# A change to a kernel

A Trainium2 kernel in raw Bass. Each change is traced through the code before it is run; then its result is given, and at the end why.

## The inputs

From the reference program:

~~~python
D_MODEL = 1024
BATCH = 1
SEQ = 1024
DEPTH = 1
DA_HEADS = 4
DA_HEAD_DIM = 64
DA_V_DIM = 2 * DA_HEAD_DIM
GLA_HEADS = 4
GLA_DK = 64
GLA_DV = 128
GLA_GATE_RANK = 16
GLA_TAU = 16.0
GLA_CHUNK = 64
MEM_LEN = 256
XA_HEADS = 4
XA_HEAD_DIM = 128
N_BRANCH = 3
PEER_HEADS = 8
PEER_N_KEYS = 128
PEER_N_EXPERTS = PEER_N_KEYS * PEER_N_KEYS
PEER_QDIM = 256
PEER_TOPK = 16
PEER_TOKEN_BLOCK = 128
Q_BLOCK = 128
RMS_EPS = 1e-6
D_IN_PROJ = (3 * DA_HEADS * 2 * DA_HEAD_DIM + 2 * GLA_HEADS * GLA_DK + 2 * GLA_HEADS * GLA_DV + GLA_GATE_RANK + XA_HEADS * XA_HEAD_DIM + N_BRANCH * D_MODEL)
kernel_name = "hybrid_diffattn_gla_memxattn_peer"
_drawn_inputs = setup_inputs
def setup_inputs(seed: int = 0) -> dict:
    key = jax.random.key(seed)
    ks = iter(jax.random.split(key, 32))
    L, D = DEPTH, D_MODEL
    f32 = jnp.float32
    def nrm(shape, scale):
        return jax.random.normal(next(ks), shape, f32) * scale
    def gain(shape):
        return 1.0 + 0.02 * jax.random.normal(next(ks), shape, f32)
    da_w = DA_HEADS * DA_V_DIM
    gla_w = GLA_HEADS * GLA_DV
    xa_w = XA_HEADS * XA_HEAD_DIM
    return {
        'x': nrm((BATCH, SEQ, D), 1.0),
        'mem': nrm((BATCH, MEM_LEN, D), 1.0),
        'mix_norm_w': gain((L, D)),
        'w_in': nrm((L, D, D_IN_PROJ), D ** -0.5),
        'da_q_norm_w': gain((L, DA_HEAD_DIM)),
        'da_k_norm_w': gain((L, DA_HEAD_DIM)),
        'da_lambda': nrm((L, 4, DA_HEAD_DIM), 0.1),
        'da_out_norm_w': gain((L, DA_V_DIM)),
        'gla_w_gate': nrm((L, GLA_GATE_RANK, GLA_HEADS * GLA_DK), GLA_GATE_RANK ** -0.5),
        'gla_b_gate': nrm((L, GLA_HEADS * GLA_DK), 0.01),
        'gla_out_norm_w': gain((L, GLA_DV)),
        'mem_norm_w': gain((L, D)),
        'w_mem_kv': nrm((L, D, 2 * xa_w), D ** -0.5),
        'xa_q_norm_w': gain((L, XA_HEAD_DIM)),
        'xa_k_norm_w': gain((L, XA_HEAD_DIM)),
        'w_br_da': nrm((L, da_w, D), da_w ** -0.5),
        'w_br_gla': nrm((L, gla_w, D), gla_w ** -0.5),
        'w_br_xa': nrm((L, xa_w, D), xa_w ** -0.5),
        'w_out': nrm((L, D, D), D ** -0.5),
        'ffn_norm_w': gain((L, D)),
        'peer_w_q': nrm((L, D, PEER_HEADS * PEER_QDIM), D ** -0.5),
        'peer_sub_keys': nrm((L, 2, PEER_N_KEYS, PEER_QDIM // 2), (PEER_QDIM // 2) ** -0.5),
        'peer_u': nrm((L, PEER_N_EXPERTS, D), D ** -0.5),
        'peer_v': nrm((L, PEER_N_EXPERTS, D), 0.1),
    }
def setup_inputs(seed=0):
    import zlib
    import numpy as np
    out = dict(_drawn_inputs(seed))
    spreads = {}
    factors = {'mix_norm_w': 3.014,
     'da_q_norm_w': 7.815,
     'da_k_norm_w': 6.785,
     'da_out_norm_w': 49.592,
     'gla_b_gate': 21.89,
     'gla_out_norm_w': 20.088,
     'mem_norm_w': 8.0,
     'xa_q_norm_w': 8.0,
     'xa_k_norm_w': 8.0,
     'ffn_norm_w': 58.279}
    for name, (base, spread) in spreads.items():
        noise = np.random.default_rng([zlib.crc32(name.encode()), seed]).standard_normal(out[name].shape)
        drawn = base * np.exp(spread * noise) if base else spread * noise
        out[name] = jnp.asarray(drawn.astype(out[name].dtype))
    for name, factor in factors.items():
        out[name] = (out[name] * factor).astype(out[name].dtype)
    return out
~~~

## The kernel

This version passes the check below. Parts that the changes do not touch are left out, as marked.

~~~python
from contextlib import ExitStack
import numpy as np
import concourse.bass as bass
from concourse import mybir
F32 = mybir.dt.float32
U32 = mybir.dt.uint32
ALU = mybir.AluOpType
ACT = mybir.ActivationFunctionType
AX = mybir.AxisListType.X
P = 128
HP = 64
D = 1024
SEQ = 1024
KC = D // P
NT = 2
T = NT * P
STEPS = SEQ // T
EPS = 1e-6
DA_H, DA_D, DA_V = 4, 64, 128
GL_H, GL_K, GL_V, GL_R, GL_TAU = 4, 64, 128, 16, 16.0
CH = 64
SUB = 16
CLAMP = 60.0 * GL_TAU
XA_H, XA_D = 4, 128
HEADS, NKEY, TOPK = 8, 128, 16
# ... lines 26 to 32 left out
C_GQK, C_GV, C_GR, C_GG = 1536, 2048, 2560, 3072
C_XQ, C_GATE = 3088, 3600
HALF = 512
# ... lines 36 to 49 left out
def units():
    return [(t, h) for t in range(NT) for h in range(DA_H)]
# ... lines 52 to 61 stand in the diff
        out += [("S", n, u, 0), ("S", n, u, 1)]
        if u:
            out += [("WT", n, u - 1), ("OV", n, u - 1)]
    out += [("WT", n, last), ("OV", n, last)]
    out += [("GQK", n), ("GV", n), ("KD", n)] + [("AT", n, t) for t in range(NT)]
    for c in range(T // CH):
        out += [("GO", n, c), ("SU", n, c)]
    out += [("GR", n), ("OT", n, 0), ("OT", n, 1)]
    for hf in range(2):
        for b in range(3):
            out += [("GATE", n, hf, b), ("BR", n, hf, b)]
    out += [("WO", n, 0), ("WO", n, 1)] + [("X2T", n, t) for t in range(NT)]
    out += [("WQ", n, 0), ("WQ", n, 1), ("SC", n, 0), ("WQ", n, 2), ("SC", n, 1)]
    if n < STEPS:
        out += [("XT", n + 1, 0), ("XT", n + 1, 1)]
    out += [("WQ", n, 3), ("SC", n, 2), ("SC", n, 3)]
    ranks = [[("R", n, t, i) for i in range(RANKS)] for t in range(NT)]
    if n < STEPS:
        f = front(n + 1)
# ... lines 81 to 87 stand in the diff
W_WIDTH = 1024
def need(kind, at, job, how):
    W_BLOCKS.extend((kind, at, job, (how, i)) for i in range(W_PARTS[how]))
for _nb in range(2):
    need("mkv", _nb * HALF, (("MK", 0), ("MV", 0))[_nb], "rows")
for _n in range(1, STEPS + 1):
# ... lines 94 to 104 stand in the diff
    for _j in range(4):
        need("wq", _j * HALF, ("WQ", _n, _j), "cols")
    if _n < STEPS:
        for _job, _at in (("K", C_DAK), ("V", C_DAV), ("Q", C_DAQ)):
            need("in", _at, (_job, _n + 1), "rows")
W_SLOTS = 5
# ... lines 111 to 113 left out
for _kind, _at, _, _part in W_BLOCKS:
# ... lines 115 to 119 left out
        parts = W_PARTS[how]
# ... lines 121 to 128 left out
PAIRS = NB // 2
DIAGS, QS = 3, 4
# ... lines 131 to 143 left out
    slot, before, use, had = [], [], [], {}
# ... lines 145 to 153 left out
        before.append(had[i][0] if i in had else None)
# ... lines 155 to 174 left out
        count = NT * PAIRS if m + 1 < STEPS else LAST_RANK
# ... lines 176 to 184 left out
    def upto(self, job, share=1.0):
# ... lines 186 to 193 left out
def build(nc, a):
    with ExitStack() as ctx:
        def sb(name, shape, dt=F32):
            return ctx.enter_context(nc.sbuf_tensor(name, shape, dt))
        def sem(name):
            return ctx.enter_context(nc.semaphore(name))
        consts = sb("consts", [P, K_END])
        ident = consts[:, K_ID:K_TRI]
# ... lines 202 to 206 left out
        eps = sb("eps", [P, 1])
        w_cols = sb("w_cols", [P, 2, KC])
# ... lines 209 to 213 left out
        w_xq = sb("w_xq", [P, XA_D])
        w_xk = sb("w_xk", [P, XA_D])
        lam = sb("lam", [P, 4])
# ... lines 217 to 223 left out
        xs = sb("xs", [P, NT, D])
        xnT = sb("xnT", [P, KC, T])
# ... lines 226 to 229 left out
        st2 = sb("st2", [P, 8])
# ... lines 231 to 240 left out
        arena = sb("arena", [P, AREA])
        def parts(x, *shape):
            names = "abcd"[:len(shape)]
            if len(shape) == 1:
                return x
            return x.rearrange(f"p ({' '.join(names)}) -> p {' '.join(names)}", **{c: s for c, s in zip(names[1:], shape[1:])})
# ... lines 247 to 256 left out
        rows = [rowbuf[:, i, :] for i in range(ROWS)]
# ... lines 258 to 264 left out
        xq = area(3584, NT, XA_H, XA_D)
# ... lines 266 to 278 left out
        kdT = area(0, NT, 2, P)
# ... lines 280 to 285 stand in the diff
        tmp = area(3072, 4, T)
# ... lines 287 to 298 left out
        bank = [ctx.enter_context(nc.psum_tensor(f"bank{i}", [P, 1024], F32)) for i in range(NBANK)]
# ... lines 300 to 306 stand in the diff
        x1_out = sem("x1_out")
# ... lines 308 to 313 left out
        const_ready = sem("const_ready")
        lam_exp = sem("lam_exp")
        norm_sq = sem("norm_sq")
        norm_rs = sem("norm_rs")
        xhat_ready = sem("xhat_ready")
# ... lines 319 to 322 left out
        sig_ready = sem("sig_ready")
# ... lines 324 to 328 left out
        state_zero = sem("state_zero")
# ... lines 330 to 349 left out
        def claim(eng, job):
            b, n = PLACE[job]
            if n:
# ... lines 353 to 358 stand in the diff
            b, n = PLACE[job]
            return bank_free[b], n + 1
        def free_sem(job):
            return bank_free[PLACE[job][0]]
        def view(job, *shape):
            return parts(bank[PLACE[job][0]][:, 0:int(np.prod(shape))], *shape)
        def w_slot(job, part=0):
            i = W_AT[job, part]
            k = {"rows": 2, "cols": KC, "two": 4}[W_BLOCKS[i][3][0]]
            return parts(W[:, i % W_SLOTS, :], k, W_WIDTH // k), w_in[i % W_SLOTS], 16 * (i // W_SLOTS + 1)
        def norm_no(what, n):
# ... lines 370 to 376 stand in the diff
            (lam_in[:, :], a["lam"].partition_broadcast(P)),
# ... lines 378 to 381 left out
        N_CONST = 16 * len(CONST_LOADS)
        x_tiles = a["x"].rearrange("(g p) d -> g p d", p=P)
        mem_tiles = a["mem"].rearrange("(g p) d -> g p d", p=P)
        y_tiles = a["y"].rearrange("(g p) d -> g p d", p=P)
        x2_halves = a["x2"].rearrange("(g j r) d -> g j r d", j=2, r=HP)
        x2_tiles = a["x2"].rearrange("(g p) d -> g p d", p=P)
# ... lines 388 to 396 stand in the diff
                for i in range(loaded[0], end):
                    kind, col, job, (how, part) = W_BLOCKS[i]
                    if i >= W_SLOTS:
                        _, _, was, (was_how, was_part) = W_BLOCKS[i - W_SLOTS]
                        if was_part + 1 == W_PARTS[was_how]:
                            sp.wait_ge(*filled(was))
                        else:
                            sp.wait_ge(w_part_used, W_EARLY.index((was, was_part)) + 1)
                    dst = W[:, i % W_SLOTS, :]
                    sp.dma_start(dst, a["w_blocks"][W_STORED[kind, col, (how, part)]]).then_inc(w_in[i % W_SLOTS], 16)
                loaded[0] = end
            def load_x(n):
                for t in range(NT):
                    sp.dma_start(xs[:, t, :], x_tiles[NT * (n - 1) + t]).then_inc(x_in[t], 16)
            def load_xr(n, t):
                if n > 1:
                    sp.wait_ge(dot_done, NT * NB * (n - 2) + NB * (t + 1))
                sp.wait_ge(x2_out[t], 16 * n)
# ... lines 415 to 423 stand in the diff
            sp.dma_start(a["memory"], memory(0)[0]).then_inc(memory_out, 16)
# ... lines 425 to 431 stand in the diff
                sp.wait_ge(merged_ready, n)
                sp.dma_start(w_ffn, a["ffn_w"].partition_broadcast(P)).then_inc(w_ffn_in, 16)
                load_blocks(("WO", n, 1))
                sp.wait_ge(*evacuated(("WO", n, 1)))
                for t in range(NT):
                    sp.dma_start(y_tiles[NT * (n - 1) + t], xs[:, t, :]).then_inc(x1_out, 16)
# ... lines 438 to 491 left out
        def _(pe):
            def token_major(job, out_of):
                ps, full = claim(pe, job)
                for part in range(4):
                    w, s, v = w_slot(job, part)
                    pe.wait_ge(s, v)
                    for t in range(NT):
                        if part or t:
                            picks.upto(job, (2 * part + t) / 8)
                        for k in range(2):
                            mm = pe.matmul(ps[:, t * HALF:(t + 1) * HALF], out_of[:, 2 * part + k, t * P:(t + 1) * P], w[:, k, :],
                                           start=part == 0 and k == 0, stop=part == 3 and k == 1)
                    mm.then_inc(full if part == 3 else w_part_used, 1)
                picks.upto(job)
            def channel_major(job, rhs):
                ps, full = claim(pe, job)
                for c in range(4):
                    w, s, v = w_slot(job, c)
                    pe.wait_ge(s, v)
                    if c:
                        picks.upto(job, c / 4)
                    for k in range(KC):
                        mm = pe.matmul(ps[:, c * T:(c + 1) * T], w[:, k, :], rhs[:, k, :], start=k == 0, stop=k == KC - 1)
                    mm.then_inc(full if c == 3 else w_part_used, 1)
                picks.upto(job)
            def turn(job, blocks, after):
                picks.upto(job)
                ps, full = claim(pe, job)
                for w in after:
                    pe.wait_ge(*w)
                for i, src in enumerate(blocks):
                    mm = pe.transpose(ps[:, i * P:(i + 1) * P], src, ident)
# ... lines 524 to 530 stand in the diff
                token_major(("V", n), xnT)
                for t in range(NT):
# ... lines 533 to 545 stand in the diff
                mm.then_inc(full, 1)
                picks.upto(("GL", n))
                ps, full = claim(pe, ("GL", n))
                pe.wait_ge(*evacuated(("GG", n)))
# ... lines 550 to 556 stand in the diff
                    pe.wait_ge(memory_in, 16 * (n - 1))
                turn(("XQT", n), [xq[:, t, h, :] for h in range(XA_H) for t in range(NT)], [(hn_done, norm_no("XQ", n))])
                for t in range(NT):
                    picks.upto(("XS", n, t))
                    ps, full = claim(pe, ("XS", n, t))
                    pe.wait_ge(*evacuated(("XQT", n)))
# ... lines 563 to 571 stand in the diff
                    for h in range(XA_H):
                        for m in range(2):
# ... lines 574 to 579 stand in the diff
                    t, h = us[u]
                    cols = (NT * (n - 1) + t + 1) * P
                    for m in range(2):
                        picks.upto(("S", n, u, m))
                        ps, full = claim(pe, ("S", n, u, m))
                        if u == 0 and m == 0:
                            pe.wait_ge(*evacuated(("QT", n, 1)))
                            pe.wait_ge(*evacuated(("KT", n, 1)))
                        rows = slice(DA_D * m, DA_D * (m + 1))
# ... lines 589 to 592 left out
                def values(u):
# ... lines 594 to 599 left out
                    pe.wait_ge(*evacuated(("WT", n, u)))
                    for k in range(nb):
                        mm = pe.matmul(ps[:, 0:P], wT[:, k * P:(k + 1) * P], kv[:, k, 1, h * DA_V:(h + 1) * DA_V], start=k == 0, stop=k == nb - 1)
# ... lines 603 to 608 stand in the diff
            def gla(n):
                channel_major(("GQK", n), xnT)
# ... lines 611 to 625 left out
                for c in range(T // CH):
# ... lines 627 to 637 left out
                    for h in range(GL_H):
                        pe.matmul(ps[tok, h * GL_V:(h + 1) * GL_V], gqi[:, h // 2, c * CH:(c + 1) * CH], state[:, h, :],
                                  start=True, stop=False)
                        mm = pe.matmul(ps[tok, h * GL_V:(h + 1) * GL_V], at_s[:, t, c2, h, :], gv[:, t, h * GL_V:(h + 1) * GL_V],
                                       start=False, stop=True)
                    mm.then_inc(full, 1)
                    picks.upto(("SU", n, c))
                    ps, full = claim(pe, ("SU", n, c))
                    for h in range(GL_H):
                        rows = slice(GL_K * (h % 2), GL_K * (h % 2 + 1))
# ... lines 648 to 660 stand in the diff
                            w, s, v = w_slot(("BR", n, hf, b), c // 2)
# ... lines 662 to 665 left out
                            for k in range(4):
                                mm = pe.matmul(ps[:, c * T:(c + 1) * T], w[:, k, (c % 2) * P:(c % 2 + 1) * P], oT[b][:, k, :], start=k == 0, stop=k == 3)
# ... lines 668 to 694 left out
            def add(c):
# ... lines 696 to 698 left out
                for h in range(2):
                    for j in range(2):
                        v = rows[SLOT[2 * c + j]]
                        mm = pe.matmul(acc[HP * j:HP * (j + 1), h * HALF:(h + 1) * HALF], diag[:, c % DIAGS, j, :], v[:, D + h * HALF:D + (h + 1) * HALF],
                                       start=c % PAIRS == 0, stop=c % PAIRS == PAIRS - 1)
                mm.then_inc(rows_added, 1)
            def slot(c):
                if c % (NT * PAIRS):
                    add(c - 1)
# ... lines 708 to 722 stand in the diff
                memory_attention(n)
# ... lines 724 to 734 left out
        def _(act):
            own = [0]
            def after(ins):
                own[0] += 1
                ins.then_inc(act_own, 1)
                act.wait_ge(act_own, own[0])
            def copy(job, dst, *shape):
# ... lines 742 to 751 stand in the diff
                act.wait_ge(*ready)
                if no > 1:
                    act.wait_ge(hn_ss, no - 1)
                act.activation(squares, src, ACT.Square).then_inc(hn_sq, 1)
# ... lines 756 to 768 stand in the diff
                if kv_released(n):
# ... lines 770 to 779 left out
                for t in range(NT):
# ... lines 781 to 787 stand in the diff
                picks.upto(("GL", n))
                act.wait_ge(*filled(("GL", n)))
                for hp in range(2):
                    ins = act.activation(gb[:, hp, :], view(("GL", n), 2, T)[:, hp, :], ACT.Identity, bias=b_gate[:, hp:hp + 1])
                ins.then_inc(free_sem(("GL", n)), 1)
                act.wait_ge(*evacuated(("GL", n)))
                ln = soft.rearrange("p a b -> p (a b)")
# ... lines 795 to 801 stand in the diff
                act.wait_ge(gla_args, n)
                act.activation(a1, gb.rearrange("p a b -> p (a b)"), ACT.Exp, scale=1.0 / GL_TAU)
# ... lines 804 to 813 left out
            def memory_attention(n):
                copy(("XQT", n), xqT.rearrange("p a b -> p (a b)"), 1024)
                for t in range(NT):
# ... lines 817 to 819 left out
                    if t:
                        picks.upto(("XPT", n, t - 1))
                        act.wait_ge(*filled(("XPT", n, t - 1)))
                    for h in range(XA_H):
                        ins = act.activation(px[:, h, :], view(job, XA_H, T)[:, h, :], ACT.Exp, scale=XA_D ** -0.5,
                                             bias=small[:, 4 + h:5 + h], accum_out=small[:, 8 + h:9 + h])
# ... lines 826 to 831 stand in the diff
                    t, h = us[u]
                    cols = (NT * (n - 1) + t + 1) * P
                    for m in range(2):
# ... lines 835 to 842 left out
                        dst = pw[:, u % 2, 0:cols] if m == 0 else p1[:, 0:cols]
                        act.activation(dst, view(job, cols), ACT.Exp, scale=SLOPE[h], bias=small[:, 14 + 2 * (u % 2) + m:15 + 2 * (u % 2) + m],
                                       accum_out=small[:, 18 + 2 * (u % 2) + m:19 + 2 * (u % 2) + m]).then_inc(free_sem(job), 1)
                def evacuate(u):
                    t, h = us[u]
                    cols = (NT * (n - 1) + t + 1) * P
                    copy(("WT", n, u), wT[:, 0:cols], cols)
                for u in range(len(us)):
# ... lines 851 to 856 stand in the diff
                copy(("GV", n), gv.rearrange("p a b -> p (a b)"), 1024)
                copy(("KD", n), kdT.rearrange("p a b c -> p (a b c)"), 512)
                for c in range(T // CH):
# ... lines 860 to 863 left out
                    act.wait_ge(*filled(job))
# ... lines 865 to 882 stand in the diff
                norm_rows([evacuated(("WO", n, 1))] * NT, xn2[:, 0, :])
# ... lines 884 to 900 left out
            def ranked(n, t):
                picks.upto(("R", n, t, 1))
                act.wait_ge(sm_arg, NT * (n - 1) + t + 1)
                act.activation(bf[:, 4, :, :].rearrange("p a b -> p (a b)"), bf[:, 4, :, :].rearrange("p a b -> p (a b)"), ACT.Exp).then_inc(sm_exp, 1)
# ... lines 905 to 907 left out
            def slot(c):
# ... lines 909 to 925 stand in the diff
                memory_attention(n)
# ... lines 927 to 939 left out
        def _(dve):
            own = [0]
            def after(ins):
                own[0] += 1
                ins.then_inc(dve_own, 1)
                dve.wait_ge(dve_own, own[0])
# ... lines 946 to 948 left out
            def wide(x, *shape):
                return x.broadcast_to([x.shape[0], *shape])
            def norm_rows(no):
                dve.wait_ge(norm_sq, no)
                ins = dve.reciprocal(st2[:, 4:6], st2[:, 2:4])
                return ins
            def norm_heads(no, src, dst, groups, width, weight, release=None, squares=sq):
                if release is not None:
                    picks.upto(release)
                dve.wait_ge(hn_sq, no)
                dve.tensor_reduce(hs[:, 0, 0:groups], squares.rearrange("p (g d) -> p g d", d=width), AX, ALU.add).then_inc(hn_ss, 1)
                dve.wait_ge(hn_rt, no)
                after(dve.reciprocal(hs[:, 2, 0:groups], hs[:, 1, 0:groups]))
                ins = dve.tensor_tensor(dst, src, wide(hs[:, 2, 0:groups].unsqueeze(2), groups, width), ALU.mult)
                if release is not None:
                    ins.then_inc(free_sem(release), 1)
                    dve.wait_ge(*evacuated(release))
                else:
                    after(ins)
                dve.tensor_tensor(weight[0](dst), weight[0](dst), weight[1], ALU.mult).then_inc(hn_done, 1)
            def grouped(x):
# ... lines 970 to 972 left out
            def heads_of(x):
                return x.rearrange("p a b c -> p (a b) c")
            def take_x(n):
                for t in range(NT):
# ... lines 977 to 983 stand in the diff
                           (grouped, wide(w_k64[:, :].unsqueeze(1), 16, DA_D)), ("K", n), sq_front)
            def queries(n):
                picks.upto(("Q", n))
                dve.wait_ge(*filled(("KT", n, 1)))
# ... lines 988 to 1001 stand in the diff
                ref = blocks[:, :, SUB // 2]
# ... lines 1003 to 1077 left out
            def gla(n):
# ... lines 1079 to 1083 left out
                for t in range(NT):
# ... lines 1085 to 1088 left out
                    for c2 in range(2):
                        tok = slice(CH * c2, CH * (c2 + 1))
                        ins = dve.tensor_tensor(at_s[tok, t, c2, :, :].rearrange("p (hp two) s -> p two hp s", two=2), ps[tok, :, :, :],
                                                tri[tok, :].unsqueeze(1).unsqueeze(1).broadcast_to([CH, 2, 2, CH]), ALU.mult)
                    ins.then_inc(free_sem(job), 1)
                for c in range(T // CH):
# ... lines 1095 to 1097 left out
                    for h in range(GL_H):
                        i = 4 * (h // 2) + c
                        rows = slice(GL_K * (h % 2), GL_K * (h % 2 + 1))
                        ins = dve.scalar_tensor_tensor(state[rows, h, :], state[rows, h, :], gebl[rows, i:i + 1], view(job, 2, GL_V)[rows, h // 2, :],
                                                       ALU.mult, ALU.add)
                    ins.then_inc(free_sem(job), 1)
                    dve.wait_ge(*evacuated(job))
            def merge(n):
                job = ("GR", n)
# ... lines 1107 to 1114 stand in the diff
                norm_heads(norm_no("GLA", n), heads_of(ogl[:, :, :, :]), heads_of(ogl[:, :, :, :]), 8, GL_V,
                           (grouped, gr.rearrange("p t (h d) -> p (t h) d", d=GL_V)))
                for hf in range(2):
                    m = flat(merged[:, 4 * hf:4 * hf + 4, :])
# ... lines 1119 to 1125 stand in the diff
                        dve.wait_ge(*evacuated(job))
                        if b:
                            ins = dve.tensor_tensor(m, m, flat(tmp), ALU.add)
                            if (hf, b) == (1, 2):
                                ins.then_inc(merged_ready, 1)
# ... lines 1131 to 1137 stand in the diff
                    dve.wait_ge(*filled(job))
                    x = xs[:, :, nb * HALF:(nb + 1) * HALF]
                    dve.tensor_tensor(x, view(job, NT, HALF), x, ALU.add).then_inc(free_sem(job), 1)
# ... lines 1141 to 1268 left out
            def finish(n, t):
                g = NT * (n - 1) + t
                dve.wait_ge(fin_in, 16 * (g + 1))
# ... lines 1272 to 1279 stand in the diff
            for i in range(2):
                x, z = lam_in[:, 2 * i * DA_D:(2 * i + 1) * DA_D], lam_in[:, (2 * i + 1) * DA_D:(2 * i + 2) * DA_D]
                ins = dve.tensor_tensor_reduce(out=x, in0=x, in1=z, scale=1.0, scalar=0.0, op0=ALU.mult, op1=ALU.add, accum_out=lam[:, i:i + 1])
            ins.then_inc(const_ready, 1)
            dve.wait_ge(lam_exp, 1)
            after(dve.tensor_tensor(lam[:, 1:2], lam[:, 3:4], lam[:, 2:3], ALU.subtract))
# ... lines 1286 to 1296 stand in the diff
                project(n)
# ... lines 1298 to 1338 left out
~~~

## The check

Each version is built for the chip and then run in the instruction-level simulator with its race detector on. The run must end, and the outputs must be finite and agree with the reference within bounds. A version can fail by a data race, a semaphore race, a deadlock, NaN or inf, wrong values, a read of memory that it has not written, or a refusal by the build. The simulator fills memory that was never written with NaN and refuses most reads of bytes that still belong to an earlier tile.

## Change 1, to the kernel above

~~~diff
--- before.py
+++ after.py
@@ -52,10 +52,13 @@
 RANKS = 6
 def front(n):
     return [("K", n), ("V", n), ("KT", n, 0), ("KT", n, 1), ("Q", n), ("QT", n, 0), ("QT", n, 1)]
+FILLS = [("GR", 1), ("GATE", 1, 0, 0), ("GATE", 1, 0, 1), ("GATE", 1, 0, 2)]
 def places_of(n):
     if n == 0:
-        return [("XT", 0, 0), ("XT", 0, 1), ("MK", 0), ("MV", 0), ("MKT", 0), ("XT", 1, 0), ("XT", 1, 1)] + front(1)
-    out = [("GG", n), ("GL", n), ("XQ", n)]
+        f = front(1)
+        return ([("XT", 0, 0), ("XT", 0, 1), ("MK", 0), ("XT", 1, 0), ("XT", 1, 1), ("MV", 0), ("MKT", 0)] + f[:5]
+                + [("XQ", 1)] + f[5:])
+    out = [("GG", n), ("GL", n)] + [("XQ", n)] * (n > 1)
     out += [("XQT", n), ("XS", n, 0), ("XS", n, 1), ("XPT", n, 0), ("XO", n, 0), ("XPT", n, 1), ("XO", n, 1)]
     last = len(units()) - 1
     for u in range(len(units())):
@@ -81,7 +84,7 @@
         return out + f[:2] + ranks[0][:2] + f[2:4] + ranks[0][2:] + f[4:5] + ranks[1][:2] + f[5:] + ranks[1][2:]
     return out + ranks[0] + ranks[1]
 NBANK = 3
-JOBS = [job for n in range(STEPS + 1) for job in places_of(n) if job[0] != "R"]
+JOBS = [job for n in range(STEPS + 1) for job in places_of(n) if job[0] != "R" and job not in FILLS]
 PLACE = {job: (i % NBANK, i // NBANK) for i, job in enumerate(JOBS)}
 W_BLOCKS = []
 W_PARTS = {"rows": 4, "cols": 4, "two": 2}
@@ -94,11 +97,17 @@
     if _n == 1:
         for _job, _at in (("K", C_DAK), ("V", C_DAV), ("Q", C_DAQ)):
             need("in", _at, (_job, 1), "rows")
-    for _job, _at in (("XQ", C_XQ), ("GQK", C_GQK), ("GV", C_GV), ("GR", C_GR)):
+    for _job, _at in (("XQ", C_XQ), ("GR", C_GR), ("GQK", C_GQK), ("GV", C_GV)) if _n == 1 else (("XQ", C_XQ), ("GQK", C_GQK), ("GV", C_GV), ("GR", C_GR)):
         need("in", _at, (_job, _n), "cols" if _job == "GQK" else "rows")
+        if (_job, _n) in FILLS:
+            for _b in range(2):
+                need("in", C_GATE + _b * D, ("GATE", 1, 0, _b), "cols")
+    if _n == 1:
+        need("in", C_GATE + 2 * D, ("GATE", 1, 0, 2), "cols")
     for _hf in range(2):
         for _b in range(3):
-            need("in", C_GATE + _b * D + _hf * HALF, ("GATE", _n, _hf, _b), "cols")
+            if ("GATE", _n, _hf, _b) not in FILLS:
+                need("in", C_GATE + _b * D + _hf * HALF, ("GATE", _n, _hf, _b), "cols")
             need(f"br{_b}", _hf * HALF, ("BR", _n, _hf, _b), "two")
     for _nb in range(2):
         need("out", _nb * HALF, ("WO", _n, _nb), "rows")
@@ -280,6 +289,10 @@
         at_s = area(512, NT, 2, GL_H, CH)
         gv = area(AREA - 1024, NT, GL_H * GL_V)
         gr = area(0, NT, GL_H * GL_V)
+        mem = rows[0].rearrange("p (t d) -> p t d", t=NT)
+        memT = parts(rows[1], KC, T)
+        squares_0 = [rows[2][:, n * D:(n + 1) * D] for n in range(2)]
+        stash = [rows[3 + i // 2][:, i % 2 * D:(i % 2 + 1) * D] for i in range(len(FILLS))]
         oT = [area(4096, 4, T), area(5120, 4, T), oT_xa]
         merged = area(0, KC, T)
         sg = area(2048, 4, T)
@@ -300,7 +313,12 @@
         acc = ctx.enter_context(nc.psum_tensor("acc", [P, D], F32))
         bank_full = [sem(f"bank_full{i}") for i in range(NBANK)]
         bank_free = [sem(f"bank_free{i}") for i in range(NBANK)]
+        ident_in = sem("ident_in")
         consts_in = sem("consts_in")
+        mem_in = [sem(f"mem_in{t}") for t in range(NT)]
+        fill_full = sem("fill_full")
+        fill_free = sem("fill_free")
+        sg_ready = sem("sg_ready")
         x_in = [sem(f"x_in{t}") for t in range(NT)]
         w_in = [sem(f"w_in{i}") for i in range(W_SLOTS)]
         w_part_used = sem("w_part_used")
@@ -353,6 +371,8 @@
                 eng.wait_ge(bank_free[b], n)
             return bank[b], bank_full[b]
         def filled(job):
+            if job in FILLS:
+                return fill_full, FILLS.index(job) + 1
             b, n = PLACE[job]
             return bank_full[b], n + 1
         def evacuated(job):
@@ -370,7 +390,7 @@
             return NORMS.index((what, n)) + 1
         block = ctx.enter_context(nc.Block())
         CONST_LOADS = [
-            (consts[:, :], a["consts"]), (w_cols[:, 0, :], a["mem_w"]), (w_cols[:, 1, :], a["mix_w"]),
+            (consts[:, P:], a["consts"][:, P:]),
             (w_q64[:, :], a["q_w"].partition_broadcast(P)), (w_k64[:, :], a["k_w"].partition_broadcast(P)),
             (w_dao[:, :], a["dao_w"].partition_broadcast(P)), (w_glo[:, :], a["glo_w"].partition_broadcast(P)),
             (w_xq[:, :], a["xq_w"].partition_broadcast(P)), (w_xk[:, :], a["xk_w"].partition_broadcast(P)),
@@ -388,9 +408,9 @@
         @block.sync
         def _(sp):
             for t in range(NT):
-                sp.dma_start(xs[:, t, :], mem_tiles[t]).then_inc(x_in[t], 16)
-            for dst, src in CONST_LOADS:
-                sp.dma_start(dst, src).then_inc(consts_in, 16)
+                sp.dma_start(mem[:, t, :], mem_tiles[t]).then_inc(mem_in[t], 16)
+            for dst, src in ((ident, a["consts"][:, 0:P]), (w_cols[:, 0, :], a["mem_w"]), (w_cols[:, 1, :], a["mix_w"])):
+                sp.dma_start(dst, src).then_inc(ident_in, 16)
             loaded = [0]
             def load_blocks(last_job):
                 end = max(i for i, block in enumerate(W_BLOCKS) if block[2] == last_job) + 1
@@ -415,9 +435,11 @@
                 for j in range(2):
                     for h in range(2):
                         sp.dma_start(xr[HP * h:HP * (h + 1), t, j, :], x2_halves[NT * (n - 1) + t, j]).then_inc(xr_in[t], 16)
+            load_blocks(("MK", 0))
+            for dst, src in CONST_LOADS:
+                sp.dma_start(dst, src).then_inc(consts_in, 16)
+            load_x(1)
             load_blocks(("MV", 0))
-            sp.wait_ge(*filled(("XT", 0, 1)))
-            load_x(1)
             load_blocks(("Q", 1))
             sp.wait_ge(*evacuated(("MKT", 0)))
             sp.wait_ge(*evacuated(("MV", 0)))
@@ -425,7 +447,7 @@
             load_blocks(("XQ", 1))
             sp.dma_start(dist, a["dist"]).then_inc(dist_in, 16)
             for n in range(1, STEPS + 1):
-                load_blocks(("GATE", n, 0, 0))
+                load_blocks(("GATE", n, 0, 2) if n == 1 else ("GATE", n, 0, 0))
                 sp.wait_ge(*filled(("OT", n, 1)))
                 load_x(n)
                 load_blocks(("WO", n, 0))
@@ -524,7 +546,7 @@
                 mm.then_inc(full, 1)
             def turn_x(n):
                 for t in range(NT):
-                    turn(("XT", n, t), [xs[:, t, k * P:(k + 1) * P] for k in range(KC)], [(xhat_ready, NT * n + t + 1)])
+                    turn(("XT", n, t), [(xs if n else mem)[:, t, k * P:(k + 1) * P] for k in range(KC)], [(xhat_ready, NT * n + t + 1)])
             def project_front(n):
                 pe.wait_ge(*evacuated(("XT", n, 1)))
                 token_major(("K", n), xnT)
@@ -533,13 +555,40 @@
                     turn(("KT", n, t), [kn[:, t, 2 * h:2 * h + 2, :].rearrange("p a b -> p (a b)") for h in range(DA_H)],
                          [(hn_done, norm_no("K", n))])
                 token_major(("Q", n), xnT)
+                if n == 1:
+                    token_major(("XQ", n), xnT)
                 if n > 2:
                     catch_up(n - 2)
                 for t in range(NT):
                     turn(("QT", n, t), [qn[:, t, 2 * h:2 * h + 2, :].rearrange("p a b -> p (a b)") for h in range(DA_H)],
                          [(hn_done, norm_no("Q", n))])
+            def fill():
+                for i, job in enumerate(FILLS):
+                    if i:
+                        pe.wait_ge(fill_free, i)
+                    for part in range(4):
+                        w, s, v = w_slot(job, part)
+                        pe.wait_ge(s, v)
+                        for half in range(2):
+                            if job[0] == "GR":
+                                for k in range(2):
+                                    mm = pe.matmul(acc[:, half * HALF:(half + 1) * HALF], xnT[:, 2 * part + k, half * P:(half + 1) * P], w[:, k, :],
+                                                   start=part == 0 and k == 0, stop=part == 3 and k == 1)
+                            else:
+                                for k in range(half * KC // 2, (half + 1) * KC // 2):
+                                    mm = pe.matmul(acc[:, part * T:(part + 1) * T], w[:, k, :], xnT[:, k, :], start=k == 0, stop=k == KC - 1)
+                            if half:
+                                mm.then_inc(fill_full if part == 3 else w_part_used, 1)
+                            yield
+            filling = fill()
+            def some(n, count):
+                if n == 1:
+                    for _ in range(count):
+                        next(filling)
             def project(n):
                 picks.upto(("GG", n))
+                if n == 1:
+                    pe.wait_ge(consts_in, N_CONST)
                 ps, full = claim(pe, ("GG", n))
                 for k in range(KC):
                     mm = pe.matmul(ps[0:GL_R, 0:T], w_gg[:, k, :], xnT[:, k, :], start=k == 0, stop=k == KC - 1)
@@ -550,7 +599,9 @@
                 for hp in range(2):
                     mm = pe.matmul(ps[:, hp * T:(hp + 1) * T], w_gate[:, hp * P:(hp + 1) * P], ggT, start=True, stop=True)
                 mm.then_inc(full, 1)
-                token_major(("XQ", n), xnT)
+                if n > 1:
+                    token_major(("XQ", n), xnT)
+                some(n, 8)
             def memory_attention(n):
                 _, mkT, mv = memory(n)
                 if n > 1:
@@ -563,9 +614,11 @@
                     for h in range(XA_H):
                         mm = pe.matmul(ps[:, h * T:(h + 1) * T], xqT[:, h, t * P:(t + 1) * P], mkT[:, h, :], start=True, stop=True)
                     mm.then_inc(full, 1)
+                    some(n, t + 1)
                 for t in range(NT):
                     turn(("XPT", n, t), [px[:, h, m * P:(m + 1) * P] for h in range(XA_H) for m in range(2)],
                          [(px_ready, NT * (n - 1) + t + 1)])
+                    some(n, 1)
                     picks.upto(("XO", n, t))
                     ps, full = claim(pe, ("XO", n, t))
                     pe.wait_ge(*evacuated(("XPT", n, t)))
@@ -574,6 +627,7 @@
                             mm = pe.matmul(ps[:, h * P:(h + 1) * P], mv[:, m, h * XA_D:(h + 1) * XA_D], pxT[:, h, m, :],
                                            start=m == 0, stop=m == 1)
                     mm.then_inc(full, 1)
+                    some(n, 2 - t)
             def diff_attention(n):
                 us = units()
                 def scores(u):
@@ -603,6 +657,7 @@
                     mm.then_inc(full, 1)
                 for u in range(len(us)):
                     scores(u)
+                    some(n, 1)
                     if u:
                         values(u - 1)
                 values(len(us) - 1)
@@ -648,13 +703,17 @@
                         mm = pe.matmul(ps[rows, (h // 2) * GL_V:(h // 2 + 1) * GL_V], kdT[tok, t, h // 2, GL_K * (h % 2):GL_K * (h % 2 + 1)],
                                        gv[tok, t, h * GL_V:(h + 1) * GL_V], start=True, stop=True)
                     mm.then_inc(full, 1)
+                    some(n, 1)
             def merge(n):
-                token_major(("GR", n), xnT)
+                if n > 1:
+                    token_major(("GR", n), xnT)
                 turn(("OT", n, 0), [oda[:, t, h, :] for h in range(4) for t in range(NT)], [(hn_done, norm_no("DA", n))])
+                some(n, 4)
                 turn(("OT", n, 1), [ogl[:, t, h, :] for h in range(4) for t in range(NT)], [(hn_done, norm_no("GLA", n))])
                 for hf in range(2):
                     for b in range(3):
-                        channel_major(("GATE", n, hf, b), xnT)
+                        if ("GATE", n, hf, b) not in FILLS:
+                            channel_major(("GATE", n, hf, b), xnT)
                         ps, full = claim(pe, ("BR", n, hf, b))
                         pe.wait_ge(*evacuated(("OT", n, b) if b < 2 else ("XO", n, 1)))
                         for c in range(4):
@@ -708,15 +767,15 @@
             def catch_up(n):
                 add(NT * PAIRS * n - 1)
             picks = Picks(slot)
-            pe.wait_ge(consts_in, N_CONST)
+            pe.wait_ge(ident_in, 48)
             for n in range(STEPS + 1):
                 if n == 0:
                     turn_x(0)
                     pe.wait_ge(*evacuated(("XT", n, 1)))
-                    token_major(("MK", 0), xnT)
-                    token_major(("MV", 0), xnT)
+                    token_major(("MK", 0), memT)
+                    turn_x(1)
+                    token_major(("MV", 0), memT)
                     turn(("MKT", 0), [xq[:, t, h, :] for h in range(XA_H) for t in range(NT)], [(hn_done, 1)])
-                    turn_x(1)
                     project_front(1)
                     continue
                 project(n)
@@ -742,10 +801,10 @@
                 picks.upto(job)
                 act.wait_ge(*filled(job))
                 act.activation(dst, view(job, *shape), ACT.Copy).then_inc(free_sem(job), 1)
-            def norm_rows(ready, squares):
+            def norm_rows(ready, squares, x=xs):
                 for t in range(NT):
                     act.wait_ge(*ready[t])
-                    after(act.activation(squares, xs[:, t, :], ACT.Square, accum_out=st2[:, t:t + 1]))
+                    after(act.activation(squares, x[:, t, :], ACT.Square, accum_out=st2[:, t:t + 1]))
                 act.activation(st2[:, 2:4], st2[:, 0:2], ACT.Sqrt, scale=1.0 / D, bias=eps[:, 0:1]).then_inc(norm_sq, 1)
             def norm_heads(no, job, src, ready, groups, width, squares=sq):
                 picks.upto(job)
@@ -756,13 +815,16 @@
                 act.wait_ge(hn_ss, no)
                 act.activation(hs[:, 1, 0:groups], hs[:, 0, 0:groups], ACT.Sqrt, scale=1.0 / width, bias=eps[:, 0:1]).then_inc(hn_rt, 1)
             def square_x(n):
-                if n:
-                    act.wait_ge(*filled(("MV", 0) if n == 1 else ("GATE", n - 1, 1, 2)))
-                norm_rows([(x_in[t], 16 * max(2 * n, 1)) for t in range(NT)], xnT[:, 0:4, :].rearrange("p a b -> p (a b)"))
+                if n < 2:
+                    norm_rows([(x_in[t] if n else mem_in[t], 16) for t in range(NT)], squares_0[n], xs if n else mem)
+                    return
+                act.wait_ge(*filled(("GATE", n - 1, 1, 2)))
+                norm_rows([(x_in[t], 16 * (2 * n - 1)) for t in range(NT)], xnT[:, 0:4, :].rearrange("p a b -> p (a b)"))
             def scale_x(n):
                 act.wait_ge(norm_rs, n + 1)
-                for t in range(NT):
-                    act.activation(xs[:, t, :], xs[:, t, :], ACT.Copy, scale=st2[:, 4 + t:5 + t]).then_inc(xhat_ready, 1)
+                x = xs if n else mem
+                for t in range(NT):
+                    act.activation(x[:, t, :], x[:, t, :], ACT.Copy, scale=st2[:, 4 + t:5 + t]).then_inc(xhat_ready, 1)
             def project_front(n):
                 norm_heads(norm_no("K", n), ("K", n), view(("K", n), 1024), filled(("K", n)), 16, DA_D, sq_front)
                 g = NT * (n - 1)
@@ -781,7 +843,12 @@
                     copy(("QT", n, t), qT[:, :, t * P:(t + 1) * P], DA_H, P)
                 if n > 1:
                     picks.upto(("R", n - 1, 1, RANKS - 1))
+            def fill_out(i):
+                act.wait_ge(fill_full, i + 1)
+                act.activation(stash[i], acc[:, :], ACT.Copy).then_inc(fill_free, 1)
             def project(n):
+                if n == 1:
+                    norm_heads(norm_no("XQ", n), ("XQ", n), view(("XQ", n), 1024), filled(("XQ", n)), 8, XA_D)
                 picks.upto(("GG", n))
                 act.wait_ge(*filled(("GG", n)))
                 act.activation(ggT, view(("GG", n), T)[0:GL_R, :], ACT.Copy).then_inc(free_sem(("GG", n)), 1)
@@ -795,7 +862,10 @@
                 after(act.activation(ln, gb.rearrange("p a b -> p (a b)"), ACT.Abs))
                 after(act.activation(ln, ln, ACT.Exp, scale=-1.0))
                 act.activation(ln, ln, ACT.Ln, bias=1.0).then_inc(gla_ln, 1)
-                norm_heads(norm_no("XQ", n), ("XQ", n), view(("XQ", n), 1024), filled(("XQ", n)), 8, XA_D)
+                if n > 1:
+                    norm_heads(norm_no("XQ", n), ("XQ", n), view(("XQ", n), 1024), filled(("XQ", n)), 8, XA_D)
+                else:
+                    fill_out(0)
             def gla_prepare(n):
                 a1 = gqi.rearrange("p a b -> p (a b)")
                 picks.upto(("GQK", n), 0.4)
@@ -826,6 +896,8 @@
                     ins.then_inc(free_sem(job), 1)
                     copy(("XPT", n, t), pxT.rearrange("p a b c -> p (a b c)"), 1024)
                     copy(("XO", n, t), oT[2][:, :, t * P:(t + 1) * P], 4, P)
+                if n == 1:
+                    fill_out(1)
             def diff_attention(n):
                 us = units()
                 def exps(u):
@@ -851,6 +923,8 @@
                     exps(u)
                     if u:
                         evacuate(u - 1)
+                if n == 1:
+                    fill_out(2)
                 evacuate(len(us) - 1)
             def gla(n):
                 norm_heads(norm_no("DA", n), ("GV", n), oda[:, :, :, :].rearrange("p a b c -> p (a b c)"), evacuated(("OV", n, 7)), 8, DA_V)
@@ -865,18 +939,30 @@
                     act.activation(ogl[tok, t, :, :].rearrange("p a b -> p (a b)"), view(job, 512)[tok, :], ACT.Copy).then_inc(free_sem(job), 1)
             def merge(n):
                 picks.upto(("GR", n))
-                act.wait_ge(*filled(("GR", n)))
-                act.activation(gr.rearrange("p a b -> p (a b)"), view(("GR", n), 1024), ACT.Sigmoid).then_inc(sig_ready, 1)
+                if n == 1:
+                    act.wait_ge(fill_free, 1)
+                    act.wait_ge(*evacuated(("SU", n, T // CH - 1)))
+                else:
+                    act.wait_ge(*filled(("GR", n)))
+                act.activation(gr.rearrange("p a b -> p (a b)"), stash[0] if n == 1 else view(("GR", n), 1024), ACT.Sigmoid).then_inc(sig_ready, 1)
                 act.wait_ge(*evacuated(("GO", n, T // CH - 1)))
                 norm_heads(norm_no("GLA", n), ("GR", n), ogl[:, :, :, :].rearrange("p a b c -> p (a b c)"), evacuated(("GO", n, T // CH - 1)), 8, GL_V)
                 copy(("OT", n, 0), oT[0].rearrange("p a b -> p (a b)"), 1024)
+                if n == 1:
+                    fill_out(3)
                 copy(("OT", n, 1), oT[1].rearrange("p a b -> p (a b)"), 1024)
                 for i in range(6):
                     job = ("GATE", n, i // 3, i % 3)
                     picks.upto(job)
-                    act.wait_ge(*filled(job))
+                    if job in FILLS:
+                        act.wait_ge(fill_free, FILLS.index(job) + 1)
+                    else:
+                        act.wait_ge(*filled(job))
                     if i:
                         act.wait_ge(*evacuated(("BR", n, (i - 1) // 3, (i - 1) % 3)))
+                    if job in FILLS:
+                        act.activation(sg.rearrange("p a b -> p (a b)"), stash[FILLS.index(job)], ACT.Sigmoid).then_inc(sg_ready, 1)
+                        continue
                     act.activation(sg.rearrange("p a b -> p (a b)"), view(job, 1024), ACT.Sigmoid).then_inc(free_sem(job), 1)
             def route(n):
                 picks.upto(("WO", n, 1))
@@ -909,17 +995,18 @@
                 if (c + 1) % (NT * PAIRS):
                     gelu(c + 1)
             picks = Picks(slot)
-            act.wait_ge(const_ready, 1)
-            act.activation(lam[:, 2:4], lam[:, 0:2], ACT.Exp).then_inc(lam_exp, 1)
             for n in range(STEPS + 1):
                 if n == 0:
+                    act.wait_ge(state_zero, 1)
                     square_x(0)
                     scale_x(0)
+                    square_x(1)
+                    scale_x(1)
+                    act.wait_ge(const_ready, 1)
+                    act.activation(lam[:, 2:4], lam[:, 0:2], ACT.Exp).then_inc(lam_exp, 1)
                     norm_heads(1, ("MK", 0), view(("MK", 0), 1024), filled(("MK", 0)), 8, XA_D)
                     copy(("MV", 0), memory(0)[2].rearrange("p a b -> p (a b)"), 1024)
                     copy(("MKT", 0), memory(0)[1].rearrange("p a b -> p (a b)"), 1024)
-                    square_x(1)
-                    scale_x(1)
                     project_front(1)
                     continue
                 project(n)
@@ -977,7 +1064,7 @@
                     job = ("XT", n, t)
                     picks.upto(job)
                     dve.wait_ge(*filled(job))
-                    dve.tensor_tensor(xnT[:, :, t * P:(t + 1) * P], view(job, KC, P), wide(w_cols[:, min(n, 1), :].unsqueeze(2), KC, P),
+                    dve.tensor_tensor((xnT if n else memT)[:, :, t * P:(t + 1) * P], view(job, KC, P), wide(w_cols[:, min(n, 1), :].unsqueeze(2), KC, P),
                                       ALU.mult).then_inc(free_sem(job), 1)
             def keys(n):
                 norm_heads(norm_no("K", n), view(("K", n), 16, DA_D), heads_of(kn), 16, DA_D,
@@ -988,14 +1075,18 @@
                 norm_heads(norm_no("Q", n), view(("Q", n), 16, DA_D), heads_of(qn), 16, DA_D,
                            (by_tile, wide(w_qs[:, :, :].unsqueeze(1), NT, 2 * DA_H, DA_D)), ("Q", n), sq_front)
             def project(n):
+                if n == 1:
+                    norm_heads(norm_no("XQ", n), view(("XQ", n), 8, XA_D), heads_of(xq), 8, XA_D,
+                               (grouped, wide(w_xq[:, :].unsqueeze(1), 8, XA_D)), ("XQ", n))
                 picks.upto(("GL", n))
                 dve.wait_ge(gla_ln, n)
                 after(dve.scalar_tensor_tensor(flat(soft), flat(gb), 0.0, flat(soft), ALU.min, ALU.subtract))
                 for hp in range(2):
                     ins = dve.tensor_tensor_scan(gb[:, hp, :], reset, soft[:, hp, :], 0.0, ALU.mult, ALU.add)
                 after(ins)
-                norm_heads(norm_no("XQ", n), view(("XQ", n), 8, XA_D), heads_of(xq), 8, XA_D,
-                           (grouped, wide(w_xq[:, :].unsqueeze(1), 8, XA_D)), ("XQ", n))
+                if n > 1:
+                    norm_heads(norm_no("XQ", n), view(("XQ", n), 8, XA_D), heads_of(xq), 8, XA_D,
+                               (grouped, wide(w_xq[:, :].unsqueeze(1), 8, XA_D)), ("XQ", n))
             def gla_prepare(n):
                 dve.wait_ge(*evacuated(("OV", n, 7)))
                 blocks = gb.rearrange("p a (i s) -> p (a i) s", s=SUB)
@@ -1107,8 +1198,11 @@
                 picks.upto(job)
                 dve.wait_ge(sig_ready, n)
                 g2 = flat(gr)
-                dve.tensor_tensor(g2, view(job, 1024), g2, ALU.mult).then_inc(free_sem(job), 1)
-                dve.wait_ge(*evacuated(job))
+                if n == 1:
+                    after(dve.tensor_tensor(g2, stash[0], g2, ALU.mult))
+                else:
+                    dve.tensor_tensor(g2, view(job, 1024), g2, ALU.mult).then_inc(free_sem(job), 1)
+                    dve.wait_ge(*evacuated(job))
                 g3 = gr.rearrange("p t (h d) -> p (t h) d", d=GL_V)
                 dve.tensor_tensor(g3, g3, wide(w_glo[:, :].unsqueeze(1), 8, GL_V), ALU.mult).then_inc(gr_ready, 1)
                 dve.wait_ge(gr_ready, n)
@@ -1119,7 +1213,10 @@
                     for b in range(3):
                         job = ("BR", n, hf, b)
                         picks.upto(("GATE", n, hf, b))
-                        dve.wait_ge(*evacuated(("GATE", n, hf, b)))
+                        if ("GATE", n, hf, b) in FILLS:
+                            dve.wait_ge(sg_ready, b + 1)
+                        else:
+                            dve.wait_ge(*evacuated(("GATE", n, hf, b)))
                         picks.upto(job)
                         dve.wait_ge(*filled(job))
                         dve.tensor_tensor(m if b == 0 else flat(tmp), view(job, 1024), flat(sg), ALU.mult).then_inc(free_sem(job), 1)
@@ -1131,7 +1228,7 @@
                             else:
                                 after(ins)
                 for t in range(NT):
-                    dve.wait_ge(x_in[t], 16 * (2 * n + 1))
+                    dve.wait_ge(x_in[t], 16 * (2 * n))
                 for nb in range(2):
                     job = ("WO", n, nb)
                     picks.upto(job)
@@ -1272,8 +1369,12 @@
                 dve.wait_ge(rows_added, (g + 1) * PAIRS)
                 dve.tensor_tensor(fin[:, :], acc[:, :], fin[:, :], ALU.add).then_inc(y_ready, 1)
             picks = Picks(slot)
-            dve.memset(eps[:, :], EPS)
+            after(dve.memset(eps[:, :], EPS))
             dve.memset(state[:, :, :], 0.0).then_inc(state_zero, 1)
+            norm_rows(1).then_inc(norm_rs, 1)
+            dve.wait_ge(ident_in, 48)
+            take_x(0)
+            norm_rows(2).then_inc(norm_rs, 1)
             dve.wait_ge(consts_in, N_CONST)
             dve.tensor_tensor(w_qs[:, :, :], wide(w_q64[:, :].unsqueeze(1), 2 * DA_H, DA_D), wide(qscale.unsqueeze(2), 2 * DA_H, DA_D), ALU.mult)
             dve.tensor_scalar(w_dao[:, :], w_dao[:, :], 1.0 - LAM_INIT, None, ALU.mult)
@@ -1286,11 +1387,8 @@
             after(dve.tensor_scalar(lam[:, 0:1], lam[:, 1:2], -LAM_INIT, None, ALU.add))
             for n in range(STEPS + 1):
                 if n == 0:
-                    norm_rows(1).then_inc(norm_rs, 1)
-                    take_x(0)
+                    take_x(1)
                     norm_heads(1, view(("MK", 0), 8, XA_D), heads_of(xq), 8, XA_D, (grouped, wide(w_xk[:, :].unsqueeze(1), 8, XA_D)), ("MK", 0))
-                    norm_rows(2).then_inc(norm_rs, 1)
-                    take_x(1)
                     keys(1)
                     queries(1)
                     continue
~~~

### Trace

1. Hunks in order.
 - Places: FILLS names four step-1 jobs; places_of(0) moves XT(1,·) before MV and puts XQ(1) between Q and QT. JOBS drops the FILLS.
 - W_BLOCKS: step 1 becomes XQ, GR, GATE0, GATE1, GQK, GV, GATE2, then the rest.
 - Buffers: mem, memT, squares_0 and stash are laid on rows[0] to rows[4].
 - Semaphores: ident_in, mem_in, fill_full, fill_free, sg_ready. filled() maps FILLS.
 - Sync queue: mem goes to rows[0]; ident and w_cols are split off; load_x(1) loses its wait.
 - PE: generator fill() into acc, some() calls, consts wait moved to project(1), XQ moved.
 - ACT: fill_out(0..3), square_x/scale_x on mem or xs, XQ norm first in project(1), merge reads stash.
 - DVE: memT, eps fenced, start reordered, XQ norm first, sg_ready waits, x_in constant lowered.

2. Does the generator run dry or stay unfinished? Yields are 4 jobs x 4 parts x 2 halves = 32. Calls: project 8; XS 1 + 2; the second loop (1+2) + (1+1) = 5; diff attention 8 units; SU 4; merge 4. The sum is 8+3+5+8+4+4 = 32. Job 0 ends in project, job 1 with memory attention, job 2 after scores(7), job 3 in merge. No StopIteration, nothing left over.

3. Do the fill handshakes lock? Job i first waits `fill_free, i`.
 - fill_out(0) ends ACT's project(1); its fill_full 1 comes from `some(n, 8)`, after GL, which ACT has already evacuated.
 - fill_out(1) follows the XO(1) copy; PE's last unit of job 1 follows XO(1)'s matmuls.
 - fill_out(2) sits before evacuate(7); PE runs scores(7), the eighth unit, then values(6). Scores(7) needs only earlier evacuations, which ACT has made.
 - fill_out(3) follows the OT0 copy; PE does OT0, four units, OT1. No cycle.

4. Are accumulations in acc sound, given zero regions? GR: half 0 writes columns 0–511 and half 1 512–1023, each its own bank, each with start once at part 0, k 0. Gate: part p writes 256 columns at 256p, so parts 0 and 1 share a bank. Part 1's start clears bits only after part 0 has completed, and the Trainium skill's PSUM page states that data stays. k runs 0–3 then 4–7, so start and stop each fall once. Interleaved matmuls target other tensors. ACT reads acc only after fill_full, and PE writes again only after fill_free.

5. Does the weight stream match PE's order? Indices: MK 0–3, MV 4–7, K 8–11, V 12–15, Q 16–19, XQ 20–23, GR 24–27, GATE0 28–31, GATE1 32–35, GQK 36–39, GV 40–43, GATE2 44–47, then BR. PE consumes Q, XQ, GR, GATE0, GATE1, GQK, GV, GATE2, BR: the same. Each nonfinal fill part bumps w_part_used once (`if half`), the final one fill_full, which filled() returns. Block 47 waits on block 42, a GV part, which PE reaches without GATE2. `load_blocks(("GATE", n, 0, 2) if n == 1 ...)` precedes the wait on OT(1,1), and PE needs GATE2 before OT1: loaded in time. The code building W_EARLY and W_STORED is left out.

6. Do banks follow PE's order at the start? XT00 b0, XT01 b1, MK b2, XT10 b0, XT11 b1, MV b2, MKT b0, K b1, V b2, KT0 b0, KT1 b1, Q b2, XQ b0, QT0 b1, QT1 b2, GG b0. PE issues exactly that. MV waits for MK's release, which DVE gives after take_x(1), and that needs XT11, which PE issues before MV. GG waits for XQ's release: both ACT and DVE now do the XQ norm before anything that waits on GG. This closes.

7. Startup on DVE and ACT. eps is fenced by `after`, then the state memset bumps state_zero, on which ACT waits: eps is written before the first Sqrt. ACT: square/sqrt (norm_sq 1), waits norm_rs 1, scales mem, squares xs, norm_sq 2, norm_rs 2, scales xs, then const_ready. DVE: norm_rows(1), ident_in 48 (three loads), take_x(0), norm_rows(2), constants, const_ready, lam_exp, take_x(1). Could the second reciprocal overwrite st2[:,4:6] while the scale of mem reads it? take_x(0) first waits for filled XT(0,1), which PE starts only at xhat_ready 2. st2[:,2:4] is rewritten only after norm_rs 1. Both close.

8. Who writes the rows views before their reads? mem: DMA, mem_in 16, one per tile, then scaled in place, then read by PE at xhat_ready. memT: take_x(0), with PE waiting on evacuated XT(0,1). stash: fill_out. Gathers into rows come after routing of step 1, whose indices descend from WO and so from merge, the last stash reader. ROWS and the place of memory(0) are in left-out lines.

9. PE constants: before project(1) it uses only ident and weights from W; w_gg and w_gate come after `consts_in, N_CONST`. ACT's b_gate follows const_ready. Every constant is covered.

10. x_in: load_x(1) gives 16, the reload 32, x(2) 48, its reload 64. Waits: square_x(1) 16, merge(1) 16*2 = 32, square_x(2) 16*3 = 48, merge(2) 64. Consistent.

11. XQ moved ahead of GL. DVE writes xq after hn_rt, which ACT raises after its QT copies, so PE has finished reading qn and, earlier, xq for MKT. The norm order K, Q, XQ is unchanged. Now xq must survive the gb and soft writes, where before it was written after the scan. The addresses of soft, gb and sq are left out, so an overlap cannot be excluded; nothing printed shows one.

12. merge(1). gr covers 0–1023, over kdT (0–511) and at_s (512–1023). Without filled(GR) what orders PE's reads? `act.wait_ge(*evacuated(("SU", n, T // CH - 1)))`: SU(3) is after GO(3) on PE. sg at 2048 is now written after only fill_free 2; but ACT has copied OT1 first, so PE has finished every read it issued before OT1. DVE's sg_ready 1, 2, 3 match b 0–2, and each later sg write waits for evacuated BR. The stash[0] product is fenced by `after` before the next multiply. free_sem and evacuated of dropped jobs are avoided on every printed path.

13. xnT stays intact for the fills: square_x(2) waits on filled GATE(1,1,2), later on PE than every fill.

14. Weighing: no printed line yields a fault; counts, waits and orders agree. The riskiest new access is the sigmoid into gr over kdT and at_s, closed by the wait on evacuated SU(3). The remaining doubt lies in unseen layouts (soft against xq, memory(0) against rows). The forecast is that the run ends with matching outputs.

Verdict before the run: it passes the check (chance of passing: 80 in 100).

### Result

The version passed the check. It also gave the right result on a Trainium2 chip.

## Why change 1 passed

A near version failed with a data race:

~~~text
RaceCondition: Single-core race (core 0)
WRITE(arena) without proper synchronization with prior op READ(arena) which is PE instruction #503, but this WRITE is only synchronized with PE instructions through #502.
Prior Instruction I-5709 :  PE Matmult wait:S[bank_free2]>=22 out=[dt.float32@bank2_set:[[1024, 64], [1, 128]]] in=[dt.float32@arena_set+398848:[[6144, 64], [1, 128]], dt.float32@arena_set+393472:[[6144, 64], [1, 64]]] start_tensor_calc=True stop_tensor_calc=True tile_size=(64, 64) tile_position=(64, 0) 
[cut]
~~~

From that version to this one:

~~~diff
--- before.py
+++ after.py
@@ -942,4 +942,5 @@
                 if n == 1:
                     act.wait_ge(fill_free, 1)
+                    act.wait_ge(*evacuated(("SU", n, T // CH - 1)))
                 else:
                     act.wait_ge(*filled(("GR", n)))
~~~

The easiest place to break was ACT's sigmoid into `gr = area(0, NT, GL_H * GL_V)`, arena columns 0–1023. These lie over `kdT = area(0, NT, 2, P)`, columns 0–511, which PE's `("SU", n, c)` matmuls read.

In the kernel before the change, ACT waited on `filled(("GR", n))`. PE issued GR after every SU, and the Trainium skill states that matmuls complete in program order, so that wait covered the kdT reads. In step 1, GR becomes a fill finished much earlier. `act.wait_ge(fill_free, 1)` therefore says nothing about SU. The added `act.wait_ge(*evacuated(("SU", n, T // CH - 1)))` does: DVE releases that bank only after SU's last matmul has filled it.

The near version lacks exactly that line. Its unprotected read is PE #503, with arena operands at 393472 and 398848. At 6144 per partition, both start at partition 64, at columns 256 and 5632: kdT with t=1, and gv with t=1. That is the first matmul of `("SU", 1, 3)`. The message does not name the writer's instruction; it is likely the `gr` sigmoid. Being ordered through #502 fits ACT's earlier wait on GO(3). The rule, that a write must be ordered after earlier reads of the same bytes, is the message's.

The trace in hindsight. The forecast was right. Step 12 decided it: it asked what replaces `filled(("GR", n))` and closed it with the wait on evacuated SU(3), the very line the near version lacks. Recounts agree: 8+3+5+8+4+4 = 32 units, block 47 against 42, x_in 16/32/48/64, and the bank order.



Steps 5, 8, 9 and 11 leaned on left-out lines (W_EARLY, ROWS and memory(0), w_gg and w_gate, the address of soft). The race-free run with right values settles in the simulator the open doubts of steps 8 and 11 about overlapping layouts; the right result on the chip agrees.

To carry over. When a job is moved earlier and a consumer's wait on it is replaced, list which earlier reads that wait covered through the engine's program order. Then check that a new wait still covers each buffer the consumer overwrites.
